# A change to a kernel

A Trainium2 kernel in Tile for eight cores. Each change is traced through the code before it is run; then its result is given, and at the end why.

## The inputs

From the reference program:

~~~python
D_MODEL = 1024
BATCH = 1
SEQ = 256
DEPTH = 2
HEAD_DIM = 64
ATT_WIDTH = D_MODEL // 2
ATT_HEADS = ATT_WIDTH // HEAD_DIM
SG_WIDTH = D_MODEL // 4
SG_GROUPS = 4
SG_GROUP_DIM = SG_WIDTH // SG_GROUPS
CONV_WIDTH = D_MODEL // 4
MIX_WIDTH = ATT_WIDTH + SG_WIDTH + CONV_WIDTH
Q_OFF = 0
K_OFF = Q_OFF + ATT_WIDTH
V_OFF = K_OFF + ATT_WIDTH
SGU_OFF = V_OFF + ATT_WIDTH
SGV_OFF = SGU_OFF + SG_WIDTH
CA_OFF = SGV_OFF + SG_WIDTH
CG_OFF = CA_OFF + CONV_WIDTH
IN_COLS = CG_OFF + CONV_WIDTH
MOBA_BLOCK = 256
MOBA_TOPK = 3
Q_CHUNK = 128
SG_CHUNK = 128
CONV_TAPS = 31
ROPE_THETA = 10000.0
N_EXPERTS = 16
N_EXPERT_GROUPS = 4
EXPERTS_PER_GROUP = N_EXPERTS // N_EXPERT_GROUPS
TOP_K = 2
D_EXPERT = D_MODEL // 2
LN_EPS = 1e-5
NEG = -1e30
DEEPNORM_ALPHA = (2.0 * DEPTH) ** 0.25
DEEPNORM_BETA = (8.0 * DEPTH) ** -0.25
kernel_name = "hymba_moba_gmlp_conformer_grouped_moe"
_drawn_inputs = setup_float32
def setup_float32(seed: int = 0) -> dict:
    key = jax.random.key(0)
    ks = jax.random.split(key, 24)
    f32 = jnp.float32
    nrm = lambda k, shape, sc: jax.random.normal(k, shape, f32) * sc
    gain = lambda k, shape: 1.0 + 0.02 * jax.random.normal(k, shape, f32)
    return {
        "x": jax.random.normal(ks[0], (BATCH, SEQ, D_MODEL), f32),
        "ln_in_g": gain(ks[1], (D_MODEL,)),
        "ln_in_b": nrm(ks[2], (D_MODEL,), 0.02),
        "w_in": nrm(ks[3], (DEPTH, D_MODEL, IN_COLS), D_MODEL ** -0.5),
        "w_out": nrm(ks[4], (DEPTH, MIX_WIDTH, D_MODEL), MIX_WIDTH ** -0.5 * DEEPNORM_BETA),
        "sg_ln_g": gain(ks[5], (DEPTH, SG_WIDTH)),
        "sg_ln_b": nrm(ks[6], (DEPTH, SG_WIDTH), 0.02),
        "sg_w": nrm(ks[7], (DEPTH, SG_GROUPS, SG_CHUNK, SG_CHUNK), SG_CHUNK ** -0.5),
        "sg_b": gain(ks[8], (DEPTH, SG_GROUPS, SG_CHUNK)),
        "conv_w": nrm(ks[9], (DEPTH, CONV_TAPS, CONV_WIDTH), CONV_TAPS ** -0.5),
        "conv_b": nrm(ks[10], (DEPTH, CONV_WIDTH), 0.02),
        "conv_ln_g": gain(ks[11], (DEPTH, CONV_WIDTH)),
        "conv_ln_b": nrm(ks[12], (DEPTH, CONV_WIDTH), 0.02),
        "ln_mix_g": gain(ks[13], (DEPTH, D_MODEL)),
        "ln_mix_b": nrm(ks[14], (DEPTH, D_MODEL), 0.02),
        "w_router": nrm(ks[15], (D_MODEL, N_EXPERTS), D_MODEL ** -0.5),
        "router_bias": nrm(ks[16], (N_EXPERTS,), 0.01),
        "w_gate": nrm(ks[17], (DEPTH, N_EXPERTS, D_MODEL, D_EXPERT), D_MODEL ** -0.5),
        "w_up": nrm(ks[18], (DEPTH, N_EXPERTS, D_MODEL, D_EXPERT), D_MODEL ** -0.5),
        "w_down": nrm(ks[19], (DEPTH, N_EXPERTS, D_EXPERT, D_MODEL), D_EXPERT ** -0.5 * DEEPNORM_BETA),
        "ln_ffn_g": gain(ks[20], (DEPTH, D_MODEL)),
        "ln_ffn_b": nrm(ks[21], (DEPTH, D_MODEL), 0.02),
    }
def setup_float32(seed=0):
    import zlib
    import numpy as np
    out = dict(_drawn_inputs(seed))
    spreads = {}
    factors = {'sg_ln_g': 14.596,
     'sg_ln_b': 17.202,
     'sg_b': 4.627,
     'conv_b': 3.012,
     'conv_ln_g': 4.413,
     'conv_ln_b': 8.0}
    for name, (base, spread) in spreads.items():
        noise = np.random.default_rng([zlib.crc32(name.encode()), seed]).standard_normal(out[name].shape)
        drawn = base * np.exp(spread * noise) if base else spread * noise
        out[name] = __import__('jax').numpy.asarray(drawn.astype(out[name].dtype))
    for name, factor in factors.items():
        out[name] = (out[name] * factor).astype(out[name].dtype)
    return out
def setup_inputs():
    return {k: jnp.asarray(v).astype(jnp.bfloat16) for k, v in setup_float32(0).items()}
~~~

## The kernel

This version passes the check below.

~~~python
import numpy as np
import ml_dtypes
from concourse import mybir
import concourse.bass as bass
BF = mybir.dt.bfloat16
F32 = mybir.dt.float32
ALU = mybir.AluOpType
ACTF = mybir.ActivationFunctionType
AX = mybir.AxisListType
GROUPS = [list(range(8))]
ALL = ("core_a", "core_b", "hbm")
ALPHA = float((2.0 * 2) ** 0.25)
EPS = 1e-5
C_GELU = 0.7978845608028654
def input_shard_spec():
    return {
        "x": (None, ALL, None),
        "sg_w": (None, None, ("core_b", "hbm"), None),
        "sg_b": (None, None, ("core_b", "hbm")),
        "w_gate": (None, ALL, None, None),
        "w_up": (None, ALL, None, None),
        "w_down": (None, ALL, None, None),
    }
def _consts():
    bf = ml_dtypes.bfloat16
    ident = np.eye(128, dtype=np.float32)
    ones = np.ones((128, 128), np.float32)
    q = np.arange(128)
    tri = (q[:, None] < q[None, :]).astype(np.float32)
    iota = np.tile(np.arange(1, 129, dtype=np.float32)[None, :], (128, 1))
    cmask = np.where(q[None, :] <= q[:, None], 0.0, -1e30).astype(np.float32)
    cb = np.concatenate([ident, ones / 1024.0, ones / 256.0, ones, cmask, tri, iota], axis=1).astype(bf)
    inv = 10000.0 ** (-np.arange(32, dtype=np.float32) / 32)
    ang = np.arange(256, dtype=np.float32)[:, None] * inv[None, :]
    cos = np.cos(ang).T
    sin = np.sin(ang).T
    c64 = np.concatenate([cos, cos], 0)
    s64 = np.concatenate([-sin, sin], 0)
    rope = np.concatenate(
        [np.concatenate([c64 * 0.125, c64], 0), np.concatenate([s64 * 0.125, s64], 0)], axis=1
    ).astype(np.float32)
    pid, t, hf, c, r, p = np.ogrid[:8, :32, :2, :2, :4, :16]
    m = (c == pid // 4) & (32 * r + 16 * hf + p <= 32 * (pid % 4) + t)
    return cb, rope, m.reshape(256, 256).astype(np.float32).astype(bf)
def kernel(tc, ins, outs):
    nc = tc.nc
    cb_np, rope_np, tril_np = _consts()
    cb_d = nc.inline_tensor(cb_np, name="k_cb")
    rope_d = nc.inline_tensor(rope_np, name="k_rope")
    tril_d = nc.inline_tensor(tril_np, name="k_tril")
    pid = nc.partition_id()
    with (
        tc.sbuf_pool(name="cst", bufs=1) as cp,
        tc.sbuf_pool(name="wts", bufs=1) as wp,
        tc.sbuf_pool(name="act", bufs=1) as ap,
        tc.sbuf_pool(name="tmp", bufs=1) as tp,
        tc.psum_pool(name="ps", bufs=8) as pp,
        tc.manual_schedule(engines={mybir.EngineType.Activation, mybir.EngineType.PE, mybir.EngineType.DVE}),
    ):
        V, S, G, T = nc.vector, nc.scalar, nc.gpsimd, nc.tensor
        def ps(shape, dt=F32):
            return pp.tile(shape, dt, name="ps", tag="ps")
        DEP = mybir.DependencyInfo(mybir.DependencyClass.Sync, mybir.DependencyReason.DATA)
        def load(out, in_, after=None):
            d = nc.sync.dma_start(out=out, in_=in_)
            if after is not None:
                tc.add_manual_dep(d.ins, after.ins.name, DEP, reason="load behind send")
            return d
        x_sb = ap.tile([32, 1024], BF, name="x_sb", tag="ot")
        load(x_sb[:], ins["x"][0])
        cb = cp.tile([128, 896], BF, name="cb")
        load(cb[:], cb_d[:, :])
        ident, o1024, o256, ones, cmask, tri, iota = (cb[:, i * 128 : (i + 1) * 128] for i in range(7))
        pa0 = cp.tile([16, 128], BF, name="pa0")
        load(pa0[0:8, :], ins["ln_in_g"][:].rearrange("(r c) -> r c", c=128))
        load(pa0[8:16, :], ins["ln_in_b"][:].rearrange("(r c) -> r c", c=128))
        pb = cp.tile([124, 128], BF, name="pb")
        load(pb[:], ins["conv_w"][:, :, :].flatten().rearrange("(r c) -> r c", c=128))
        locs = {}
        def load_loc(l, parts, after=None):
            if l not in locs:
                locs[l] = wp.tile([128, 8, 1024], BF, name=f"loc{l}", tag="loc")
            w = ins["w_in"][l].rearrange("(k p) c -> p k c", p=128)
            for i in parts:
                load(locs[l][:, :, i * 256 : (i + 1) * 256], w[:, :, 1536 + i * 256 : 1792 + i * 256], after)
        def load_qkv(l, after=None):
            w = ins["w_in"][l].rearrange("(k p) c -> p k c", p=128)
            qk = wp.tile([128, 8, 2, 64], BF, name=f"qk{l}", tag="qk")
            load(qk[:, :, 0, :], w[:, :, bass.ds(pid * 64, 64)], after)
            load(qk[:, :, 1, :], w[:, :, bass.ds(pid * 64 + 512, 64)], after)
            v = wp.tile([128, 8, 2, 64], BF, name=f"wv{l}", tag="wv")
            load(v[:, :, 0, :], w[:, :, bass.ds(pid * 64 + 1024, 64)], after)
            qs = wp.tile([128, 8, 2, 64], BF, name=f"qs{l}", tag="qs")
            G.tensor_copy(qs[:, :, :, 0:32], qk[:, :, :, 32:64])
            G.tensor_copy(qs[:, :, :, 32:64], qk[:, :, :, 0:32])
            G.tensor_copy(v[:, :, 1, :], v[:, :, 0, :])
            return qk, qs, v
        wos = {}
        def load_out(l, parts, after=None):
            if l not in wos:
                wos[l] = wp.tile([128, 8, 1024], BF, name=f"wo{l}", tag="wo")
            w = ins["w_out"][l].rearrange("(k p) c -> p k c", p=128)
            for i in parts:
                load(wos[l][:, 2 * i : 2 * i + 2, :], w[:, 2 * i : 2 * i + 2, :], after)
        moe = {}
        def load_exp(l, nm, e, after=None):
            key = {"g": "w_gate", "u": "w_up", "d": "w_down"}[nm]
            shp = [128, 4, 1024] if nm == "d" else [128, 8, 512]
            w = wp.tile(shp, BF, name=f"w{nm}{l}{e}", tag=f"wd{e}" if nm == "d" else f"w{nm}{l}{e}")
            src = ins[key][l, e].rearrange("(k p) f -> p k f", p=128)
            n = shp[1] // 2
            for i in range(2):
                load(w[:, i * n : (i + 1) * n, :], src[:, i * n : (i + 1) * n, :], after)
            moe[(l, nm, e)] = w
        qkv = load_qkv(0)
        load_loc(0, (1, 0))
        paA = cp.tile([8, 128], BF, name="paA")
        paB = cp.tile([76, 128], BF, name="paB")
        rw = cp.tile([1, 272], BF, name="rw")
        wr_b = cp.tile([128, 8, 16], BF, name="wr_b")
        sgw = ap.tile([32, 2, 4, 128], BF, name="sgw", tag="fr1")
        tril = cp.tile([32, 256], BF, name="tril")
        rope = cp.tile([128, 2, 256], F32, name="rope")
        off = {}
        r = 0
        for n in ("sg_ln_g", "sg_ln_b", "conv_ln_g", "conv_ln_b", "conv_b", "ln_mix_g", "ln_mix_b", "ln_ffn_g", "ln_ffn_b"):
            off[n] = r
            r += 16 if n.startswith("ln") else 4
        nrow = r
        def load_rows(names, tr):
            for n in names:
                m = 16 if n.startswith("ln") else 4
                o = off[n]
                dst = paA[o : o + m, :] if o < 8 else paB[o - 8 : o - 8 + m, :]
                load(dst, ins[n][:, :].flatten().rearrange("(r c) -> r c", c=128), tr)
        epst = cp.tile([128, 2], F32, name="epst")
        G.memset(epst[:, 0:1], EPS)
        G.memset(epst[:, 1:2], 4 * EPS)
        S.preload_act_table_set("natural_log_exp_and_others")
        def bcast(apx, n):
            return apx.unsqueeze(1).to_broadcast([128, n, apx.shape[-1]])
        class Norm:
            def __init__(self, z, n, ones_ap, gb, nm, eps=0):
                self.z, self.n, self.o, self.nm, self.eps = z, n, ones_ap, nm, eps
                self.g, self.b = (a.unsqueeze(2).to_broadcast([128, n, 32]) for a in gb)
            def squares(self):
                self.zz = tp.tile([128, self.n, 2, 32], BF, name=f"zz{self.nm}")
                V.tensor_copy(self.zz[:, :, 0, :], self.z)
                S.activation(self.zz[:, :, 1, :], self.z, ACTF.Square)
            def sums(self):
                self.st = ps([128, 64])
                for k in range(self.n):
                    T.matmul(self.st[:], self.o, self.zz[:, k].rearrange("p a t -> p (a t)"), start=(k == 0), stop=(k == self.n - 1))
            def rstd(self):
                self.var = tp.tile([128, 32], F32, name=f"var{self.nm}")
                S.activation(self.var[:], self.st[:, 0:32], ACTF.Square)
                V.tensor_tensor(self.var[:], self.st[:, 32:64], self.var[:], op=ALU.subtract)
                S.activation(self.var[:], self.var[:], ACTF.Ln, bias=epst[:, self.eps : self.eps + 1])
                S.activation(self.var[:], self.var[:], ACTF.Exp, scale=-0.5)
            def center(self):
                self.d = tp.tile([128, self.n, 32], F32, name=f"d{self.nm}")
                V.tensor_tensor(self.d[:], self.z, bcast(self.st[:, 0:32], self.n), op=ALU.subtract)
                V.tensor_tensor(self.d[:], self.d[:], self.g, op=ALU.mult)
            def scale(self):
                V.tensor_tensor(self.d[:], self.d[:], bcast(self.var[:], self.n), op=ALU.mult)
            def shift(self, out, eng=None):
                (eng or V).tensor_tensor(out, self.d[:], self.b, op=ALU.add)
        def coll(dst, dst_ap, src_ap, **kw):
            with tc.collective(replica_groups=GROUPS, shared_outs=[dst[:]], sems=1) as cc:
                inc = cc.remote_dma_broadcast_einops(dst_ap, src_ap, remote_sem=cc.sems[0], **kw)
                cc.wait_inc(cc.sems[0], inc, acquire=[dst[:]])
                return cc.last_trigger
        def split(dst_hi, dst_lo, src):
            V.tensor_copy(dst_hi, src)
            V.tensor_tensor(dst_lo, src, dst_hi, op=ALU.subtract)
        pT0 = cp.tile([128, 16], F32, name="pT0")
        tx = ps([128, 8, 32], BF)
        for k in range(8):
            T.transpose(tx[:, k, :], x_sb[:, k * 128 : (k + 1) * 128], ident[0:32, 0:32])
        h_own = ap.tile([128, 8, 32], F32, name="h_own0", tag="h_own")
        hb = ap.tile([128, 8, 32], BF, name="hb0", tag="hb")
        xz = ap.tile([128, 8, 32], F32, name="xz", tag="z")
        V.tensor_copy(xz[:], tx[:])
        ln = Norm(xz[:], 8, o1024, (pT0[:, 0:8], pT0[:, 8:16]), "8")
        ln.squares()
        ln.sums()
        t = ps([128, 16], BF)
        T.transpose(t[:], pa0[:], ident[0:16, 0:16])
        V.tensor_copy(pT0[:], t[:])
        ln.rstd()
        ln.center()
        ln.scale()
        ln.shift(hb[:])
        ln.shift(h_own[:])
        S.preload_act_table_set("exp_and_others")
        cwT = cp.tile([128, 124], F32, name="cwT")
        t = ps([128, 124], BF)
        T.transpose(t[:], pb[:], ident[0:124, 0:124])
        V.tensor_scalar(cwT[:], t[:], 0.5, None, op0=ALU.mult)
        def taps(l, h):
            return cwT[:, l * 62 : (l + 1) * 62].rearrange("p (j h) -> p h j", h=2)[:, h]
        def diag_pool(dg, l, h, step):
            for j in range(0, 31, step):
                m = min(step, 31 - j)
                G.tensor_tensor(
                    dg[:, h, j : j + m, :],
                    ident.unsqueeze(1).to_broadcast([128, m, 128]),
                    taps(l, h)[:, j : j + m].unsqueeze(2).to_broadcast([128, m, 128]),
                    op=ALU.mult,
                )
        def diag_dve(dg, l, h):
            for j in range(31):
                V.tensor_scalar(dg[:, h, j, :], ident, taps(l, h)[:, j : j + 1], None, op0=ALU.mult)
        diag = wp.tile([128, 2, 31, 128], BF, name="dg0", tag="dg")
        pT = cp.tile([128, 96], F32, name="pT")
        wrg = cp.tile([128, 2, 8, 16], F32, name="wrg")
        gwb = cp.tile([32, 4, 16], F32, name="gwb")
        rbias = cp.tile([32, 16], F32, name="rbias")
        wsT = cp.tile([128, 2, 4, 2, 32], BF, name="wsT")
        nident = cp.tile([32, 32], F32, name="nident")
        def prm(name, l, n=8):
            return pT[:, off[name] + n * l : off[name] + n * l + n]
        def prepare_rows(pa, o, n):
            t = ps([128, 96], BF)
            T.transpose(t[:, 0:n], pa[:], ident[0:n, 0:n])
            V.tensor_copy(pT[:, o : o + n], t[:, 0:n])
        def prepare_mixer():
            sgm = ap.tile([32, 8, 256], BF, name="sgm", tag="fs0")
            sgv = sgw[:].rearrange("t l g (r h p) -> t (l g) h r p", h=2, p=16)
            for h in range(2):
                for c in range(2):
                    o = h * 128 + c * 64
                    G.tensor_tensor(
                        sgm[:, :, o : o + 64].rearrange("t a (r p) -> t a r p", p=16),
                        sgv[:, :, h],
                        tril[:, o : o + 64].rearrange("t (r p) -> t r p", p=16).unsqueeze(1).to_broadcast([32, 8, 4, 16]),
                        op=ALU.mult,
                    )
            t = ps([128, 16, 32], BF)
            for a in range(8):
                for h in range(2):
                    T.transpose(t[:, a * 2 + h, :], sgm[:, a, h * 128 : (h + 1) * 128], ident[0:32, 0:32])
            S.activation(wsT[:], t[:].rearrange("p (l g h) t -> p l g h t", l=2, g=4), ACTF.Copy)
        def prepare_router():
            onef = cp.tile([128, 32], F32, name="onef")
            G.memset(onef[:], 1.0)
            G.tensor_scalar(nident[:], ident[0:32, 0:32], -1.0, None, op0=ALU.mult)
            wsum = cp.tile([128, 4, 16], F32, name="wsum")
            wrx = tp.tile([128, 8, 16], F32, name="wrx")
            for l in range(2):
                V.tensor_tensor(wrg[:, l], wr_b[:], prm("ln_mix_g", l).unsqueeze(2).to_broadcast([128, 8, 16]), op=ALU.mult)
                V.tensor_reduce(wsum[:, l, :], wrg[:, l].rearrange("p k e -> p e k"), axis=AX.X, op=ALU.add)
                V.tensor_tensor(wrx[:], wr_b[:], prm("ln_mix_b", l).unsqueeze(2).to_broadcast([128, 8, 16]), op=ALU.mult)
                V.tensor_reduce(wsum[:, 2 + l, :], wrx[:].rearrange("p k e -> p e k"), axis=AX.X, op=ALU.add)
            t = ps([32, 80])
            T.matmul(t[:, 0:64], onef[:], wsum[:].rearrange("p a e -> p (a e)"), start=True, stop=True)
            T.matmul(t[:, 64:80], ones[0:1, 0:32], rw[:, 0:16], start=True, stop=True)
            V.tensor_copy(gwb[:].rearrange("p a e -> p (a e)"), t[:, 0:64])
            V.tensor_scalar(rbias[:], t[:, 64:80], 0.5, None, op0=ALU.add)
        Hp = cp.tile([128, 8, 8, 32], BF, name="Hp")
        gr = cp.tile([128, 9, 2, 2, 32], BF, name="gr")
        G.memset(gr[:, 0], 0.0)
        def gather_h(hb):
            return coll(Hp, Hp[:].rearrange("p r k t -> p r (k t)"), hb[:].rearrange("p k t -> p (k t)"), repeat="R p f -> S p R f")
        for l in range(2):
            tr = gather_h(hb)
            if l == 0:
                load_loc(0, (2, 3), tr)
                load(rope[:], rope_d[:, :].rearrange("p (a t) -> p a t", a=2), tr)
                load_rows(("sg_ln_g", "sg_ln_b"), tr)
                load(sgw[:], ins["sg_w"][:, :, :, :].rearrange("l g t s -> t l g s"), tr)
                load(tril[:], tril_d[bass.ds(pid * 32, 32), :], tr)
                load_out(0, (2,), tr)
            else:
                load_exp(1, "g", 0, tr)
            qk, qs, wv = qkv
            loc = locs[l]
            hl = ap.tile([128, 8, 2, 32], BF, name="hl", tag="hl")
            S.activation(hl[:, :, 0, :], h_own[:], ACTF.Copy)
            V.tensor_tensor(hl[:, :, 1, :], h_own[:], hb[:], op=ALU.subtract)
            if l == 0:
                diag_pool(diag, 0, 0, 8)
                diag_dve(diag, 0, 1)
            def own_cols(base):
                p = ps([128, 4, 2, 32])
                for m in range(4):
                    for k in range(8):
                        T.matmul(p[:, m].rearrange("p a t -> p (a t)"), loc[:, k, base + m * 128 : base + (m + 1) * 128], hl[:, k].rearrange("p a t -> p (a t)"), start=(k == 0), stop=(k == 7))
                return p
            def join(nm, p):
                o = ap.tile([128, 4, 32], F32, name=nm, tag=nm)
                V.tensor_copy(o[:], p[:, :, 1, :])
                V.tensor_tensor(o[:], o[:], p[:, :, 0, :], op=ALU.add)
                return o
            uv = join("uv", own_cols(0))
            pga = own_cols(512)
            gs1 = tp.tile([128, 4, 32], F32, name="gs1")
            S.activation(gs1[:], uv[:], ACTF.Square)
            V.tensor_scalar(gs1[:], gs1[:], 0.044715, 1.0, op0=ALU.mult, op1=ALU.add)
            V.tensor_tensor(gs1[:], gs1[:], uv[:], op=ALU.mult)
            ga_ = join("ga_", pga)
            tg = ap.tile([128, 2, 32], F32, name="tg", tag="tg")
            S.activation(tg[:], ga_[:, 2:4, :], ACTF.Tanh, scale=0.5)
            S.activation(gs1[:], gs1[:], ACTF.Tanh, scale=C_GELU)
            S.preload_act_table_set("natural_log_exp_and_others")
            glu = ap.tile([128, 2, 32], F32, name="glu", tag="glu")
            V.scalar_tensor_tensor(glu[:], tg[:], 1.0, ga_[:, 0:2, :], op0=ALU.add, op1=ALU.mult)
            gs_ = ap.tile([128, 2, 2, 32], BF, name="gs_", tag="gs_")
            split(gs_[:, :, 0, :], gs_[:, :, 1, :], glu[:])
            tr = coll(gr, gr[:, 1:9].rearrange("p r a b t -> p r (a b t)"), gs_[:].rearrange("p a b t -> p (a b t)"), repeat="R p f -> S p R f")
            if l == 0:
                load(wr_b[:], ins["w_router"][:, :].rearrange("(k p) e -> p k e", p=128), tr)
                load(rw[:, 0:16], ins["router_bias"][:].unsqueeze(0), tr)
                load_out(0, (3,), tr)
                load_rows(("conv_ln_g", "conv_ln_b", "conv_b", "ln_mix_g", "ln_mix_b", "ln_ffn_g", "ln_ffn_b"), tr)
                load(rw[:, 16:272], ins["sg_b"][:, :, :].flatten().unsqueeze(0), tr)
                load_out(0, (0, 1), tr)
            else:
                load_exp(1, "u", 0, tr)
            guv = ap.tile([128, 4, 32], F32, name="guv", tag="guv")
            V.scalar_tensor_tensor(guv[:], gs1[:], 1.0, uv[:], op0=ALU.add, op1=ALU.mult)
            pqk = ps([128, 2, 256])
            for s_, w_ in ((0, qk), (1, qs)):
                for k in range(8):
                    T.matmul(pqk[:, s_, :], w_[:, k].rearrange("p a c -> p (a c)"), Hp[:, :, k, :], start=(k == 0), stop=(k == 7))
            pv = ps([128, 256])
            for k in range(8):
                T.matmul(pv[:], wv[:, k].rearrange("p a c -> p (a c)"), Hp[:, :, k, :], start=(k == 0), stop=(k == 7))
            if l == 0:
                prepare_rows(paA, 0, 8)
            lnv = Norm(guv[:, 2:4, :], 2, o256, (prm("sg_ln_g", l, 2), prm("sg_ln_b", l, 2)), "v", eps=1)
            lnv.squares()
            lnv.sums()
            rt = ap.tile([128, 2, 256], F32, name="rt", tag="rt")
            V.tensor_tensor(rt[:], pqk[:], rope[:], op=ALU.mult)
            vT = ap.tile([128, 256], BF, name="vT", tag="vT")
            S.activation(vT[:], pv[:], ACTF.Copy)
            qT = ap.tile([64, 256], BF, name="qT", tag="qT")
            kT = ap.tile([64, 256], BF, name="kT", tag="kT")
            V.tensor_tensor(qT[:], rt[0:64, 0, :], rt[0:64, 1, :], op=ALU.add)
            V.tensor_tensor(kT[:], rt[64:128, 0, :], rt[64:128, 1, :], op=ALU.add)
            lnv.rstd()
            lnv.center()
            sc = ps([128, 384])
            T.matmul(sc[:, 0:128], ident, cmask, start=True, stop=False)
            T.matmul(sc[:, 0:128], qT[:, 0:128], kT[:, 0:128], start=False, stop=True)
            T.matmul(sc[:, 256:384], ident, cmask, start=True, stop=False)
            T.matmul(sc[:, 256:384], qT[:, 128:256], kT[:, 128:256], start=False, stop=True)
            T.matmul(sc[:, 128:256], qT[:, 128:256], kT[:, 0:128], start=True, stop=True)
            lnv.scale()
            vn = ap.tile([128, 2, 32], F32, name="vn", tag="vn")
            lnv.shift(vn[:])
            vhl = ap.tile([128, 2, 2, 32], BF, name="vhl", tag="vhl")
            split(vhl[:, 0], vhl[:, 1], vn[:])
            gw = ap.tile([128, 2, 2, 64], BF, name="gw", tag="gw")
            G.tensor_copy(gw[:, :, :, 32:64], gs_[:])
            V.tensor_copy(gw[:, :, :, 0:32], gr[:, bass.ds(pid, 1)].rearrange("p o a b t -> p (o a) b t"))
            nm = tp.tile([128, 2], F32, name="nm")
            V.tensor_reduce(nm[:, 0:1], sc[:, 0:128], axis=AX.X, op=ALU.max, negate=True)
            V.tensor_reduce(nm[:, 1:2], sc[:, 128:384], axis=AX.X, op=ALU.max, negate=True)
            cv = ps([128, 2, 2, 32])
            def conv(h):
                for j in range(31):
                    T.matmul(cv[:, h], diag[:, h, j, :], gw[:, h, :, 2 + j : 34 + j], start=(j == 0), stop=(j == 30))
            conv(0)
            pvt = ps([128, 2, 128], BF)
            for a in range(2):
                T.transpose(pvt[:, a, :], vT[:, a * 128 : (a + 1) * 128], ident)
            vtp = ps([32, 2, 256], BF)
            for a in range(2):
                for h in range(2):
                    T.transpose(vtp[:, a, h * 128 : (h + 1) * 128], vhl[:, a, h, :], ident)
            conv(1)
            P = ap.tile([128, 384], BF, name="P", tag="P")
            sm = tp.tile([128, 2], F32, name="sm")
            S.activation(P[:, 0:128], sc[:, 0:128], ACTF.Exp, bias=nm[:, 0:1], accum_out=sm[:, 0:1])
            S.activation(P[:, 128:384], sc[:, 128:384], ACTF.Exp, bias=nm[:, 1:2], accum_out=sm[:, 1:2])
            vh = ap.tile([32, 2, 256], BF, name="vh", tag="vh")
            V.tensor_copy(vh[:], vtp[:])
            va = ap.tile([128, 2, 2, 256], BF, name="va", tag="fr0")
            tr = coll(va, va[:].rearrange("p h a c -> p h (a c)"), vh[:].rearrange("p a c -> p (a c)"), repeat="R (h p) f -> S (R p) h f", sizes={"h": 2, "p": 16})
            vd = ap.tile([128, 2, 128], BF, name="vd", tag="vd")
            S.activation(vd[:], pvt[:], ACTF.Copy)
            rc = tp.tile([128, 2], F32, name="rc")
            V.reciprocal(rc[:], sm[:])
            V.tensor_scalar(P[:, 0:128], P[:, 0:128], rc[:, 0:1], None, op0=ALU.mult)
            V.tensor_scalar(P[:, 128:384], P[:, 128:384], rc[:, 1:2], None, op0=ALU.mult)
            if l == 0:
                prepare_rows(paB, 8, nrow - 8)
            zc = ap.tile([128, 2, 32], F32, name="zc", tag="zc")
            V.tensor_tensor(zc[:], cv[:, :, 0, :], prm("conv_b", l, 2).unsqueeze(2).to_broadcast([128, 2, 32]), op=ALU.add)
            V.tensor_tensor(zc[:], cv[:, :, 1, :], zc[:], op=ALU.add)
            lnc = Norm(zc[:], 2, o256, (prm("conv_ln_g", l, 2), prm("conv_ln_b", l, 2)), "c")
            lnc.squares()
            ptp = ps([128, 384], BF)
            for i in range(3):
                T.transpose(ptp[:, i * 128 : (i + 1) * 128], P[:, i * 128 : (i + 1) * 128], ident)
            lnc.sums()
            PT = ap.tile([128, 384], BF, name="PT", tag="PT")
            V.tensor_copy(PT[:], ptp[:])
            yp = ps([128, 256])
            T.matmul(yp[:, 0:128], vd[:, 0, :], PT[:, 0:128], start=True, stop=True)
            T.matmul(yp[:, 128:256], vd[:, 0, :], PT[:, 128:256], start=True, stop=False)
            T.matmul(yp[:, 128:256], vd[:, 1, :], PT[:, 256:384], start=False, stop=True)
            ya = ap.tile([128, 8, 32], BF, name="ya", tag="ya")
            S.activation(ya[:].rearrange("p s t -> p (s t)"), yp[:], ACTF.Copy)
            yr = ap.tile([128, 8, 32], BF, name="yr", tag="yr")
            tr = coll(yr, yr[:], ya[:], rearrange="R p S f -> S p R f")
            if l == 0:
                load_exp(0, "g", 0, tr)
                load_exp(0, "u", 0, tr)
                load_exp(0, "g", 1, tr)
                load_exp(0, "u", 1, tr)
            else:
                load_exp(1, "g", 1, tr)
                load_exp(1, "u", 1, tr)
                load_exp(1, "d", 0, tr)
            yh = ap.tile([128, 4, 2, 32], BF, name="yh", tag="yh")
            lnc.rstd()
            lnc.center()
            lnc.scale()
            hc = ap.tile([128, 2, 32], F32, name="hc", tag="hc")
            lnc.shift(hc[:])
            th = ap.tile([128, 2, 32], F32, name="th", tag="th")
            S.activation(th[:], hc[:], ACTF.Exp, scale=-1.0)
            V.tensor_scalar(th[:], th[:], 1.0, None, op0=ALU.add)
            V.reciprocal(th[:], th[:])
            V.tensor_tensor(th[:], th[:], hc[:], op=ALU.mult)
            split(yh[:, 2:4, 0, :], yh[:, 2:4, 1, :], th[:])
            if l == 0:
                prepare_mixer()
                prepare_router()
            ysf = ap.tile([128, 2, 32], F32, name="ysf", tag="ysf")
            pm = [ps([128, 32]) for _ in range(2)]
            for g in range(4):
                o = pm[g // 2][(g % 2) * 64 : (g % 2) * 64 + 64, :]
                T.matmul(o, ones[0:1, 0:64], rw[:, 16 + l * 128 + g * 32 : 48 + l * 128 + g * 32], start=True, stop=False)
                for i in range(4):
                    T.matmul(o, va[:, i // 2, i % 2, g * 64 : (g + 1) * 64], wsT[:, l, g, i // 2, :], start=False, stop=(i == 3))
            for h in range(2):
                V.scalar_tensor_tensor(ysf[:, h, :], pm[h][:], 0.5, guv[:, h, :], op0=ALU.mult, op1=ALU.mult)
            split(yh[:, 0:2, 0, :], yh[:, 0:2, 1, :], ysf[:])
            wo = wos[l]
            mx = ps([128, 8, 2, 32])
            yt = ap.tile([128, 4, 32], BF, name="yt", tag="yt")
            yrv = yr[:].rearrange("p (i b) t -> p i b t", b=2)
            V.tensor_copy(yt[0:64], yrv[0:64, :, 0, :])
            V.tensor_copy(yt[64:128], yrv[64:128, :, 1, :])
            for i in (2, 3):
                for d in range(8):
                    T.matmul(mx[:, d].rearrange("p a t -> p (a t)"), wo[:, 4 + i, d * 128 : (d + 1) * 128], yh[:, i].rearrange("p a t -> p (a t)"), start=(i == 2 and d == 0), stop=False, skip_group_check=True)
            for d in range(8):
                for i in range(4):
                    T.matmul(mx[:, d, 0, :], wo[:, i, d * 128 : (d + 1) * 128], yt[:, i, :], start=False, stop=False, skip_group_check=True)
            for i in (0, 1):
                for d in range(8):
                    T.matmul(mx[:, d].rearrange("p a t -> p (a t)"), wo[:, 4 + i, d * 128 : (d + 1) * 128], yh[:, i].rearrange("p a t -> p (a t)"), start=False, stop=(i == 1 and d == 7), skip_group_check=True)
            z = ap.tile([128, 8, 32], F32, name="z", tag="z")
            V.scalar_tensor_tensor(z[:], h_own[:], ALPHA, mx[:, :, 0, :], op0=ALU.mult, op1=ALU.add)
            V.tensor_tensor(z[:], z[:], mx[:, :, 1, :], op=ALU.add)
            h_mid = ap.tile([128, 8, 32], F32, name="h_mid", tag="h_mid")
            hmb = ap.tile([128, 8, 32], BF, name="hmb", tag="hb")
            ln = Norm(z[:], 8, o1024, (prm("ln_mix_g", l), prm("ln_mix_b", l)), "8")
            ln.squares()
            pr = ps([32, 16])
            for k in range(8):
                T.matmul(pr[:], z[:, k, :], wrg[:, l, k, :], start=(k == 0), stop=(k == 7))
            ln.sums()
            ln.rstd()
            S.preload_act_table_set("exp_and_others")
            ln.center()
            junk = tp.tile([32, 32], F32, name="junk")
            mt = tp.tile([32, 2], F32, name="mt")
            V.scalar_tensor_tensor(junk[:], ln.st[0:32, 0:32], 1.0, ident[0:32, 0:32], op0=ALU.mult, op1=ALU.mult, accum_out=mt[:, 0:1])
            lg = tp.tile([32, 16], F32, name="lg")
            V.scalar_tensor_tensor(lg[:], gwb[:, l, :], mt[:, 0:1], pr[:], op0=ALU.mult, op1=ALU.subtract)
            V.scalar_tensor_tensor(junk[:], ln.var[0:32, :], 1.0, nident[:], op0=ALU.mult, op1=ALU.mult, accum_out=mt[:, 1:2])
            ln.scale()
            V.scalar_tensor_tensor(lg[:], lg[:], mt[:, 1:2], gwb[:, 2 + l, :], op0=ALU.mult, op1=ALU.add)
            ln.shift(hmb[:])
            sg = tp.tile([32, 16], F32, name="sg")
            S.activation(sg[:], lg[:], ACTF.Tanh, scale=0.5)
            bi = tp.tile([32, 16], F32, name="bi")
            V.scalar_tensor_tensor(bi[:], sg[:], 0.5, rbias[:], op0=ALU.mult, op1=ALU.add)
            htm = ap.tile([32, 1040], BF, name="htm", tag="htm")
            tps = ps([32, 1024], BF)
            for k in range(8):
                T.transpose(tps[:, k * 128 : (k + 1) * 128], hmb[:, k, :], ident)
            S.activation(htm[:, 0:512], tps[:, 0:512], ACTF.Copy)
            S.activation(htm[:, 512:1024], tps[:, 512:1024], ACTF.Copy)
            V.tensor_scalar(sg[:], sg[:], 0.5, 0.5, op0=ALU.mult, op1=ALU.add)
            b4 = bi[:].rearrange("p (g e) -> p g e", e=4)
            pr6 = tp.tile([32, 4, 6], F32, name="pr6")
            b22 = bi[:].rearrange("p (g a b) -> p g a b", a=2, b=2)
            V.tensor_tensor(pr6[:, :, 0:2], b4[:, :, 0:2], b4[:, :, 2:4], op=ALU.add)
            V.tensor_tensor(pr6[:, :, 2:4], b22[:, :, :, 0], b22[:, :, :, 1], op=ALU.add)
            V.tensor_tensor(pr6[:, :, 4:5], b4[:, :, 0:1], b4[:, :, 3:4], op=ALU.add)
            V.tensor_tensor(pr6[:, :, 5:6], b4[:, :, 1:2], b4[:, :, 2:3], op=ALU.add)
            gs = tp.tile([32, 4], F32, name="gs")
            V.tensor_reduce(gs[:], pr6[:], axis=AX.X, op=ALU.max)
            gm = tp.tile([32, 1], F32, name="gm")
            V.tensor_reduce(gm[:], gs[:], axis=AX.X, op=ALU.max)
            pen = tp.tile([32, 4], F32, name="pen")
            V.tensor_scalar(pen[:], gs[:], gm[:], -1e9, op0=ALU.is_lt, op1=ALU.mult)
            mb = tp.tile([32, 16], F32, name="mb")
            V.tensor_tensor(mb[:].rearrange("p (g e) -> p g e", e=4), b4, pen[:].unsqueeze(2).to_broadcast([32, 4, 4]), op=ALU.add)
            m8 = tp.tile([32, 8], F32, name="m8")
            V.max(out=m8[:], in_=mb[:])
            ga = tp.tile([32, 16], F32, name="ga")
            gsum = tp.tile([32, 1], F32, name="gsum")
            V.scalar_tensor_tensor(ga[:], mb[:], m8[:, 1:2], sg[:], op0=ALU.is_ge, op1=ALU.mult, accum_out=gsum[:])
            V.reciprocal(gsum[:], gsum[:])
            V.tensor_scalar(htm[:, 1024:1040], ga[:], gsum[:], 0.5, op0=ALU.mult, op1=ALU.mult)
            Ht = ap.tile([128, 2, 1040], BF, name="Ht", tag="Ht")
            tr = coll(Ht, Ht[:], htm[:], repeat="R (h p) f -> S (R p) h f", sizes={"h": 2, "p": 16})
            if l == 0:
                load_exp(0, "d", 0, tr)
                load_exp(0, "d", 1, tr)
                load_loc(1, (1, 0, 2, 3), tr)
                qkv = load_qkv(1, tr)
                load_out(1, (2, 3), tr)
            else:
                load_exp(1, "d", 1, tr)
            ln.shift(h_mid[:])
            gall = Ht[:, :, bass.ds(pid * 2 + 1024, 2)]
            mk = tp.tile([128, 2, 2], BF, name="mk")
            V.tensor_scalar(mk[:], gall, 0.0, None, op0=ALU.not_equal)
            gsel = tp.tile([128, 2, 2], F32, name="gsel")
            V.tensor_copy(gsel[:], gall)
            pp_ = ps([128, 2, 2])
            T.matmul(pp_[:].rearrange("p c e -> p (c e)"), tri, mk[:].rearrange("p c e -> p (c e)"), start=True, stop=False, skip_group_check=True)
            T.matmul(pp_[:, 1, :], ones, mk[:, 0, :], start=False, stop=True, skip_group_check=True)
            pos = tp.tile([128, 4], F32, name="pos")
            V.scalar_tensor_tensor(pos[:], pp_[:].rearrange("p c e -> p (c e)"), 1.0, mk[:].rearrange("p c e -> p (c e)"), op0=ALU.add, op1=ALU.mult)
            Sl = ap.tile([128, 2, 2, 64], BF, name="Sl", tag="Sl")
            V.tensor_tensor(
                Sl[:].rearrange("p c e s -> p (c e) s"),
                iota[:, 0:64].unsqueeze(1).to_broadcast([128, 4, 64]),
                pos[:].unsqueeze(2).to_broadcast([128, 4, 64]),
                op=ALU.is_equal,
            )
            Sg = ap.tile([128, 2, 2, 64], BF, name="Sg", tag="Sg")
            G.tensor_tensor(
                Sg[:].rearrange("p c e s -> p (c e) s"),
                Sl[:].rearrange("p c e s -> p (c e) s"),
                gsel[:].rearrange("p c e -> p (c e)").unsqueeze(2).to_broadcast([128, 4, 64]),
                op=ALU.mult,
            )
            X = ap.tile([128, 8, 128], BF, name="X", tag="fs0")
            for hf in range(2):
                pX = ps([128, 4, 128])
                for k in range(4):
                    for c in range(2):
                        T.matmul(pX[:, k, :], Ht[:, c, (hf * 4 + k) * 128 : (hf * 4 + k + 1) * 128], Sl[:, c].rearrange("p e s -> p (e s)"), start=(c == 0), stop=(c == 1))
                if hf == 0:
                    V.tensor_copy(X[:, 0:4, :], pX[:])
                else:
                    S.activation(X[:, 4:8, :], pX[:], ACTF.Copy)
            acts = ap.tile([128, 2, 4, 64], BF, name="acts", tag="acts")
            def gate_up(e):
                pg, pu = (ps([128, 4, 64]) for _ in range(2))
                for p, w_ in ((pg, moe[(l, "g", e)]), (pu, moe[(l, "u", e)])):
                    for m in range(4):
                        for k in range(8):
                            T.matmul(p[:, m, :], w_[:, k, m * 128 : (m + 1) * 128], X[:, k, e * 64 : (e + 1) * 64], start=(k == 0), stop=(k == 7))
                tt = tp.tile([128, 4, 64], F32, name="tt")
                S.activation(tt[:], pg[:], ACTF.Tanh, scale=0.5)
                V.scalar_tensor_tensor(tt[:], tt[:], 1.0, pg[:], op0=ALU.add, op1=ALU.mult)
                V.tensor_tensor(acts[:, e], tt[:], pu[:], op=ALU.mult)
            gate_up(0)
            gate_up(1)
            S.preload_act_table_set("natural_log_exp_and_others")
            SgT = ap.tile([128, 256], BF, name="SgT", tag="SgT")
            pst = ps([128, 2, 128], BF)
            for c in range(2):
                T.transpose(pst[:, c, :], Sg[:, c].rearrange("p e s -> p (e s)"), ident)
            V.tensor_copy(SgT[:].rearrange("p (r c q) -> p c r q", c=2, q=16), pst[:].rearrange("p c (r q) -> p c r q", q=16))
            Y = ap.tile([128, 1024], BF, name="Y", tag="rt")
            for n in range(2):
                pY = ps([128, 512])
                for m in range(4):
                    for e in range(2):
                        T.matmul(pY[e * 64 : (e + 1) * 64, :], acts[:, e, m, :], moe[(l, "d", e)][:, m, n * 512 : (n + 1) * 512], start=(m == 0), stop=(m == 3))
                if n == 0:
                    V.tensor_copy(Y[:, 0:512], pY[:])
                else:
                    S.activation(Y[:, 512:1024], pY[:], ACTF.Copy)
            frs = []
            for hf in range(2):
                fs = ap.tile([128, 8, 4, 32], BF, name=f"fs{hf}", tag=f"fs{hf}")
                for d in (0, 2):
                    po = ps([128, 2, 256])
                    for i in range(2):
                        dd = hf * 4 + d + i
                        T.matmul(po[:, i, :], Y[:, dd * 128 : (dd + 1) * 128], SgT[:], start=True, stop=True)
                    src = po[:].rearrange("p d (s t) -> p s d t", s=8)
                    if d == 0:
                        V.tensor_copy(fs[:, :, 0:2, :], src)
                    else:
                        S.activation(fs[:, :, 2:4, :], src, ACTF.Copy)
                fr = ap.tile([128, 8, 128], BF, name=f"fr{hf}", tag=f"fr{hf}")
                tr = coll(fr, fr[:], fs[:].rearrange("p s k t -> p s (k t)"), rearrange="R p S f -> S p R f")
                frs.append(fr)
            if l == 0:
                diag = wp.tile([128, 2, 31, 128], BF, name="dg1", tag="dg")
                diag_pool(diag, 1, 0, 4)
                diag_pool(diag, 1, 1, 4)
            if l == 0:
                load_out(1, (0, 1), tr)
            pf = ps([128, 8, 32])
            for hf in range(2):
                for r_ in range(8):
                    T.matmul(pf[:, hf * 4 : hf * 4 + 4, :].rearrange("p k t -> p (k t)"), ident, frs[hf][:, r_, :], start=(r_ == 0), stop=(r_ == 7))
            z2 = ap.tile([128, 8, 32], F32, name="z2", tag="z")
            V.scalar_tensor_tensor(z2[:], h_mid[:], ALPHA, pf[:], op0=ALU.mult, op1=ALU.add)
            h_own = ap.tile([128, 8, 32], F32, name="h_own", tag="h_own")
            hb = ap.tile([128, 8, 32], BF, name="hb", tag="hb")
            ln = Norm(z2[:], 8, o1024, (prm("ln_ffn_g", l), prm("ln_ffn_b", l)), "8")
            ln.squares()
            ln.sums()
            ln.rstd()
            S.preload_act_table_set("exp_and_others")
            ln.center()
            ln.scale()
            ln.shift(hb[:])
            if l == 0:
                ln.shift(h_own[:])
        ot = ap.tile([32, 1024], BF, name="ot", tag="ot")
        for hf in range(2):
            pt = ps([32, 512], BF)
            for k in range(4):
                T.transpose(pt[:, k * 128 : (k + 1) * 128], hb[:, hf * 4 + k, :], ident)
            if hf == 0:
                V.tensor_copy(ot[:, 0:512], pt[:])
            else:
                S.activation(ot[:, 512:1024], pt[:], ACTF.Copy)
        og = wp.tile([32, 8, 1024], BF, name="og", tag="wo")
        coll(og, og[:], ot[:], repeat="R p f -> S p R f")
        nc.sync.dma_start(out=outs[0][0].rearrange("(r p) d -> p r d", p=32), in_=og[:])
~~~

## The check

Each version is built for the chip and then run in the instruction-level simulator with its race detector on. The run must end, and the outputs must be finite and agree with the reference within bounds. A version can fail by a data race, a semaphore race, a deadlock, NaN or inf, wrong values, a read of memory that it has not written, or a refusal by the build. The simulator fills memory that was never written with NaN and refuses most reads of bytes that still belong to an earlier tile. Tile gives a tile its slot at its first write; tiles of one tag take their slots in the order in which the code first writes them, while other ready work may be reordered; a deadlock over slots is found when the kernel is built. The race detector takes semaphore waits and drains, with what follows from them, as order. Queue order serves between TensorE's matmuls and transposes, except in the row-tile case below; on another engine it does not order a compute instruction's write after an earlier compute instruction's read, whatever the distance. It also counts as data races, when nothing orders them, two engines on one PSUM bank and 32-partition quadrant, reads included; two matmuls from different row tiles of one tiling mode into one bank and quadrant; and two Pool instructions in which different Q7 cores both read or both write the same 16 partitions, the cores being counted from each operand's start partition. A wait on an engine's compute instruction covers its earlier compute instructions. Most reads of SBUF or PSUM bytes last written under another tensor's name are refused, padding included.

## Change 1, to the kernel above

~~~diff
--- before.py
+++ after.py
@@ -4,6 +4,7 @@
 import concourse.bass as bass
 BF = mybir.dt.bfloat16
 F32 = mybir.dt.float32
+I32 = mybir.dt.int32
 ALU = mybir.AluOpType
 ACTF = mybir.ActivationFunctionType
 AX = mybir.AxisListType
@@ -225,7 +226,7 @@
             T.transpose(t[:, 0:n], pa[:], ident[0:n, 0:n])
             V.tensor_copy(pT[:, o : o + n], t[:, 0:n])
         def prepare_mixer():
-            sgm = ap.tile([32, 8, 256], BF, name="sgm", tag="fs0")
+            sgm = ap.tile([32, 8, 256], BF, name="sgm", tag="fs")
             sgv = sgw[:].rearrange("t l g (r h p) -> t (l g) h r p", h=2, p=16)
             for h in range(2):
                 for c in range(2):
@@ -532,75 +533,99 @@
             T.matmul(pp_[:, 1, :], ones, mk[:, 0, :], start=False, stop=True, skip_group_check=True)
             pos = tp.tile([128, 4], F32, name="pos")
             V.scalar_tensor_tensor(pos[:], pp_[:].rearrange("p c e -> p (c e)"), 1.0, mk[:].rearrange("p c e -> p (c e)"), op0=ALU.add, op1=ALU.mult)
-            Sl = ap.tile([128, 2, 2, 64], BF, name="Sl", tag="Sl")
-            V.tensor_tensor(
-                Sl[:].rearrange("p c e s -> p (c e) s"),
-                iota[:, 0:64].unsqueeze(1).to_broadcast([128, 4, 64]),
-                pos[:].unsqueeze(2).to_broadcast([128, 4, 64]),
-                op=ALU.is_equal,
-            )
-            Sg = ap.tile([128, 2, 2, 64], BF, name="Sg", tag="Sg")
-            G.tensor_tensor(
-                Sg[:].rearrange("p c e s -> p (c e) s"),
-                Sl[:].rearrange("p c e s -> p (c e) s"),
-                gsel[:].rearrange("p c e -> p (c e)").unsqueeze(2).to_broadcast([128, 4, 64]),
-                op=ALU.mult,
-            )
-            X = ap.tile([128, 8, 128], BF, name="X", tag="fs0")
-            for hf in range(2):
-                pX = ps([128, 4, 128])
-                for k in range(4):
+            pcnt = ps([1, 2])
+            T.matmul(pcnt[:], ones[:, 0:1], mk[:, 0, :], start=True, stop=False)
+            T.matmul(pcnt[:], ones[:, 0:1], mk[:, 1, :], start=False, stop=True)
+            cnt = tp.tile([1, 1], I32, name="cnt")
+            def gather(p):
+                ps_ = pos
+                if p:
+                    ps_ = tp.tile([128, 4], F32, name="posp")
+                    V.tensor_scalar(ps_[:], pos[:], -64.0 * p, None, op0=ALU.add)
+                Sl = ap.tile([128, 2, 2, 64], BF, name="Sl", tag=f"Sl{min(p, 1)}")
+                V.tensor_tensor(
+                    Sl[:].rearrange("p c e s -> p (c e) s"),
+                    iota[:, 0:64].unsqueeze(1).to_broadcast([128, 4, 64]),
+                    ps_[:].unsqueeze(2).to_broadcast([128, 4, 64]),
+                    op=ALU.is_equal,
+                )
+                if p == 0:
+                    V.tensor_reduce(cnt[:], pcnt[:], axis=AX.X, op=ALU.max)
+                X = ap.tile([128, 8, 128], BF, name="X", tag=f"X{min(p, 1)}")
+                for hf in range(2):
+                    pX = ps([128, 4, 128])
+                    for k in range(4):
+                        for c in range(2):
+                            T.matmul(pX[:, k, :], Ht[:, c, (hf * 4 + k) * 128 : (hf * 4 + k + 1) * 128], Sl[:, c].rearrange("p e s -> p (e s)"), start=(c == 0), stop=(c == 1))
+                    if hf == 0:
+                        V.tensor_copy(X[:, 0:4, :], pX[:])
+                    else:
+                        S.activation(X[:, 4:8, :], pX[:], ACTF.Copy)
+                return Sl, X
+            fs = ap.tile([128, 8, 8, 32], BF, name="fs", tag="fs")
+            def experts(npass, first):
+                po = [None] * 4
+                for p in range(npass):
+                    Sl, X = first if p == 0 else gather(p)
+                    acts = ap.tile([128, 2, 4, 64], BF, name="acts", tag="acts")
+                    Sg = ap.tile([128, 2, 2, 64], BF, name="Sg", tag="Sg")
+                    V.tensor_tensor(
+                        Sg[:].rearrange("p c e s -> p (c e) s"),
+                        Sl[:].rearrange("p c e s -> p (c e) s"),
+                        gsel[:].rearrange("p c e -> p (c e)").unsqueeze(2).to_broadcast([128, 4, 64]),
+                        op=ALU.mult,
+                    )
+                    for e in range(2):
+                        pg, pu = (ps([128, 4, 64]) for _ in range(2))
+                        for q_, w_ in ((pg, moe[(l, "g", e)]), (pu, moe[(l, "u", e)])):
+                            for m in range(4):
+                                for k in range(8):
+                                    T.matmul(q_[:, m, :], w_[:, k, m * 128 : (m + 1) * 128], X[:, k, e * 64 : (e + 1) * 64], start=(k == 0), stop=(k == 7))
+                        tt = tp.tile([128, 4, 64], F32, name="tt")
+                        S.activation(tt[:], pg[:], ACTF.Tanh, scale=0.5)
+                        V.scalar_tensor_tensor(tt[:], tt[:], 1.0, pg[:], op0=ALU.add, op1=ALU.mult)
+                        V.tensor_tensor(acts[:, e], tt[:], pu[:], op=ALU.mult)
+                    if p == npass - 1:
+                        S.preload_act_table_set("natural_log_exp_and_others")
+                    SgT = ap.tile([128, 256], BF, name="SgT", tag="SgT")
+                    pst = ps([128, 2, 128], BF)
                     for c in range(2):
-                        T.matmul(pX[:, k, :], Ht[:, c, (hf * 4 + k) * 128 : (hf * 4 + k + 1) * 128], Sl[:, c].rearrange("p e s -> p (e s)"), start=(c == 0), stop=(c == 1))
-                if hf == 0:
-                    V.tensor_copy(X[:, 0:4, :], pX[:])
-                else:
-                    S.activation(X[:, 4:8, :], pX[:], ACTF.Copy)
-            acts = ap.tile([128, 2, 4, 64], BF, name="acts", tag="acts")
-            def gate_up(e):
-                pg, pu = (ps([128, 4, 64]) for _ in range(2))
-                for p, w_ in ((pg, moe[(l, "g", e)]), (pu, moe[(l, "u", e)])):
-                    for m in range(4):
-                        for k in range(8):
-                            T.matmul(p[:, m, :], w_[:, k, m * 128 : (m + 1) * 128], X[:, k, e * 64 : (e + 1) * 64], start=(k == 0), stop=(k == 7))
-                tt = tp.tile([128, 4, 64], F32, name="tt")
-                S.activation(tt[:], pg[:], ACTF.Tanh, scale=0.5)
-                V.scalar_tensor_tensor(tt[:], tt[:], 1.0, pg[:], op0=ALU.add, op1=ALU.mult)
-                V.tensor_tensor(acts[:, e], tt[:], pu[:], op=ALU.mult)
-            gate_up(0)
-            gate_up(1)
-            S.preload_act_table_set("natural_log_exp_and_others")
-            SgT = ap.tile([128, 256], BF, name="SgT", tag="SgT")
-            pst = ps([128, 2, 128], BF)
-            for c in range(2):
-                T.transpose(pst[:, c, :], Sg[:, c].rearrange("p e s -> p (e s)"), ident)
-            V.tensor_copy(SgT[:].rearrange("p (r c q) -> p c r q", c=2, q=16), pst[:].rearrange("p c (r q) -> p c r q", q=16))
-            Y = ap.tile([128, 1024], BF, name="Y", tag="rt")
-            for n in range(2):
-                pY = ps([128, 512])
-                for m in range(4):
-                    for e in range(2):
-                        T.matmul(pY[e * 64 : (e + 1) * 64, :], acts[:, e, m, :], moe[(l, "d", e)][:, m, n * 512 : (n + 1) * 512], start=(m == 0), stop=(m == 3))
-                if n == 0:
-                    V.tensor_copy(Y[:, 0:512], pY[:])
-                else:
-                    S.activation(Y[:, 512:1024], pY[:], ACTF.Copy)
-            frs = []
-            for hf in range(2):
-                fs = ap.tile([128, 8, 4, 32], BF, name=f"fs{hf}", tag=f"fs{hf}")
-                for d in (0, 2):
-                    po = ps([128, 2, 256])
-                    for i in range(2):
-                        dd = hf * 4 + d + i
-                        T.matmul(po[:, i, :], Y[:, dd * 128 : (dd + 1) * 128], SgT[:], start=True, stop=True)
-                    src = po[:].rearrange("p d (s t) -> p s d t", s=8)
-                    if d == 0:
-                        V.tensor_copy(fs[:, :, 0:2, :], src)
+                        T.transpose(pst[:, c, :], Sg[:, c].rearrange("p e s -> p (e s)"), ident)
+                    V.tensor_copy(SgT[:].rearrange("p (r c q) -> p c r q", c=2, q=16), pst[:].rearrange("p c (r q) -> p c r q", q=16))
+                    Y = ap.tile([128, 1024], BF, name="Y", tag="rt")
+                    for n in range(2):
+                        pY = ps([128, 512])
+                        for m in range(4):
+                            for e in range(2):
+                                T.matmul(pY[e * 64 : (e + 1) * 64, :], acts[:, e, m, :], moe[(l, "d", e)][:, m, n * 512 : (n + 1) * 512], start=(m == 0), stop=(m == 3))
+                        if n == 0:
+                            V.tensor_copy(Y[:, 0:512], pY[:])
+                        else:
+                            S.activation(Y[:, 512:1024], pY[:], ACTF.Copy)
+                    for j in range(4):
+                        if p == 0:
+                            po[j] = ps([128, 2, 256])
+                        for i in range(2):
+                            dd = j * 2 + i
+                            T.matmul(po[j][:, i, :], Y[:, dd * 128 : (dd + 1) * 128], SgT[:], start=(p == 0 and i == 0), stop=(p == npass - 1 and i == 1), skip_group_check=True)
+                for j in range(4):
+                    src = po[j][:].rearrange("p d (s t) -> p s d t", s=8)
+                    if j % 2 == 0:
+                        V.tensor_copy(fs[:, :, 2 * j : 2 * j + 2, :], src)
                     else:
-                        S.activation(fs[:, :, 2:4, :], src, ACTF.Copy)
-                fr = ap.tile([128, 8, 128], BF, name=f"fr{hf}", tag=f"fr{hf}")
-                tr = coll(fr, fr[:], fs[:].rearrange("p s k t -> p s (k t)"), rearrange="R p S f -> S p R f")
-                frs.append(fr)
+                        S.activation(fs[:, :, 2 * j : 2 * j + 2, :], src, ACTF.Copy)
+            first = gather(0)
+            ET = mybir.EngineType
+            nmax = nc.values_load(cnt[0:1, 0:1], engines=(ET.PE, ET.Activation, ET.DVE), min_val=0, max_val=256)
+            with tc.If(nmax <= 64) as few:
+                experts(1, first)
+            with few.Else():
+                with tc.If(nmax <= 128) as some:
+                    experts(2, first)
+                with some.Else():
+                    experts(4, first)
+            fr = ap.tile([128, 8, 256], BF, name="fr", tag="fr0")
+            tr = coll(fr, fr[:], fs[:].rearrange("p s k t -> p s (k t)"), rearrange="R p S f -> S p R f")
             if l == 0:
                 diag = wp.tile([128, 2, 31, 128], BF, name="dg1", tag="dg")
                 diag_pool(diag, 1, 0, 4)
@@ -608,9 +633,8 @@
             if l == 0:
                 load_out(1, (0, 1), tr)
             pf = ps([128, 8, 32])
-            for hf in range(2):
-                for r_ in range(8):
-                    T.matmul(pf[:, hf * 4 : hf * 4 + 4, :].rearrange("p k t -> p (k t)"), ident, frs[hf][:, r_, :], start=(r_ == 0), stop=(r_ == 7))
+            for r_ in range(8):
+                T.matmul(pf[:].rearrange("p k t -> p (k t)"), ident, fr[:, r_, :], start=(r_ == 0), stop=(r_ == 7))
             z2 = ap.tile([128, 8, 32], F32, name="z2", tag="z")
             V.scalar_tensor_tensor(z2[:], h_mid[:], ALPHA, pf[:], op0=ALU.mult, op1=ALU.add)
             h_own = ap.tile([128, 8, 32], F32, name="h_own", tag="h_own")
~~~

### Trace

1. The diff in order.
 - `I32` is added.
 - `sgm` moves from tag `fs0` to `fs`.
 - `pcnt` (one PSUM bank, [1,2]) and `cnt` ([1,1] int32) are new.
 - `gather(p)` builds `Sl` (tags `Sl0`/`Sl1`) and `X` (tags `X0`/`X1`, formerly in `fs0`).
 - One `fs` [128,8,8,32] replaces `fs0`/`fs1`.
 - `experts(npass, first)` holds the gate/up, down and scatter work, with four `po` banks accumulating over passes. `Sg` moves from Pool to DVE.
 - `values_load` feeds a nested `tc.If` with 1, 2 or 4 passes.
 - One collective into `fr` (tag `fr0`, [128,8,256]) replaces two, and `pf` sums eight matmuls of 256 columns.

2. Count. `T.matmul(pcnt[:], ones[:, 0:1], mk[:, 0, :], start=True, stop=False)` contracts 128 partitions with M=1, N=2; the second matmul adds chunk 1. Both write the same two columns of one bank, so the group is ordinary. The result is the token count of each local expert, an integer of at most 256, exact in fp32. `V.tensor_reduce(cnt[:], pcnt[:], axis=AX.X, op=ALU.max)` reads one PSUM input and writes SBUF. It is a maximum, not a sum, so an int32 output loses nothing. `cnt` is written in `gather(0)`, and `first = gather(0)` stands before `values_load`, so the register read follows a write of those four bytes under that name.

3. Does the slot arithmetic hold over passes? `pos` is the rank 1..count, or 0 when unselected. Pass 0 matches `iota` 1..64. Pass 1 uses pos−64: rank 65 gives 1, rank 128 gives 64, unselected gives −64 and matches nothing. Pass 3 subtracts 192, so rank 256 gives 64. The branches cover counts ≤64, ≤128 and ≤256, which is every count. `Sl` zeroes tokens outside the window and `Sg` multiplies the same `Sl`, so each token is counted in one pass only.

4. `po` accumulation. A tile is [128,2,256] fp32, 2048 bytes, exactly one bank. For `npass` 1: i=0 carries `start=True`, which by the Trainium skill's PSUM page clears the bits of the whole bank on the written quadrants; i=1 has `start=False`, finds its columns clear and overwrites. For `npass` 4, p=1 onward: no start at all, bits set on both halves, so both add. The last matmul, p=3, i=1, carries the stop. No other group shares those banks, since each tile takes a whole bank. The half-bank pattern gives the right sums.

5. Can eight banks run dry? During p=0 the transients `pg`,`pu` (two pairs), `pst` and two `pY` come first, then four `po` are written. At p=1, four are held and four remain for `pX` (two), then `pg`,`pu`, `pg`,`pu`, `pst`, `pY`, `pY`. Each transient's last reader (a DVE or ACT copy or product) needs nothing from a later bank. At the `pg`,`pu` of e=1 at most four are live and `pst` waits on `tt`'s readers, which are free to run. `po` is released after its final copy, which depends only on the last pass. No cycle appears.

6. Bank conflicts at the exit: `po[0]` and `po[2]` are read by DVE, `po[1]` and `po[3]` by ACT, in different banks. `pg` is read by ACT then DVE, as tracked dependencies. `pY` uses output partitions 0–63 and 64–127, with all K=128: these are column tiles, not row tiles.

7. Does work inside the branches use an engine outside the three that load the register? `gather` and `experts` use only V, S and T. `Sg`, formerly `G.tensor_tensor`, is now `V.tensor_tensor`; `Sl` bf16 and `gsel` fp32 both lie in SBUF at start partition 0, so the two inputs share a quadrant. No DMA or collective is issued in a branch. The list `(ET.PE, ET.Activation, ET.DVE)` matches. Different cores may take different branches, but the collective comes after, outside them, so all cores meet it.

8. Waits crossing the branches. `moe` loads are issued before the If, on SP; their first reads fall inside. The `fs` writers in every branch must follow the preceding reader of that slot (`sgm`'s transposes in layer 0, the sent collective in layer 1), and the collective must follow the writers of whichever branch ran. No semaphore is hand-written here; Tile emits them and balances them across branches. The printed lines show no producer inside a branch that would be skipped while a reader outside needs it: all three branches write all of `fs` (columns 0–7 in j=0..3), and nothing else from them is read later.

9. Activation tables. Tanh needs `exp_and_others`, active at entry since the preload after the mixing norm's `rstd`. Each branch preloads the logarithm set once, after its last Tanh (`p == npass - 1`). `gather`'s Copy is present in every set. At the join all three paths hold the logarithm set, as the next `rstd` requires.

10. Slots. `X0` and `Sl0` stay live until p=0 of whichever branch runs; passes 1–3 use `X1`, `Sl1`, `posp`, single slots whose previous readers are earlier matmuls and the `Sg` product of the same branch. The old shared tag `fs0`, where `X` preceded `fs0`, is gone. That matters: `fs` is now written while later passes still make `X`, and it no longer contends with it. `Y` on `rt` comes after `rt`'s readers, long finished.

11. Collective shape. `fs[:].rearrange("p s k t -> p s (k t)")` gives [128,8,256], and `fr` is [128,8,256]; `pf` is [128,8,32], 256 columns. Index dd=2j+i is k, matching `fs[:, :, 2j:2j+2, :]` and `z2`'s layout. Tag `fr0` earlier held `va`, read in the mixer before; the collective names `shared_outs=[dst[:]]`. `sgw` alone keeps `fr1`. Eight matmuls form one group in one bank.

12. Space. `fr0` grows 2048, `X0`/`X1` add 4096, `Sl1` adds 512, and `fs1` gives back 2048: about 4.5 KiB. The weights are 136,704 bytes, constants about 16.4 KB, activations about 43.1 KB, temporaries about 6 KB: near 202 KB against about 212,800. The margin is about 10 KB, more than 5 KiB.

13. Weighing. Every arithmetic, bank and slot question closes. The riskiest new access is `fs`, written in one of three runtime branches and read by the collective; the complete writes in all branches and Tile's own synchronisation close it. The residual doubt is how the conditional combines with manual scheduling, which no printed line decides. The forecast is a pass.

Verdict before the run: it passes the check (chance of passing: 70 in 100).

### Result

The version passed the check.

## Why change 1 passed

A near version deadlocked:

~~~text
concourse.bass_interp.DeadlockException: Deadlock detected!
Tile Sl_1245 (needed by I-1246, InstTensorTensor from kernel.py::546) is waiting for a slot of tag 'Sl' (without tag= or offset=, a tile's tag is its name) of pool 'act' (bufs=1); all of that tag's slots are held by Sl_838.
If the tiles on a line above must be live at the same time, raise bufs= for their tag or give some of them another tag.
Core 0, ins I-1249, InstMatmult from kernel.py::559 deadlocked waiting for instruction I-1246, InstTensorTensor from kernel.py::546 to complete in instruction I-1249
[cut]
~~~

From that version to this one:

~~~diff
--- before.py
+++ after.py
@@ -543,5 +543,5 @@
                     ps_ = tp.tile([128, 4], F32, name="posp")
                     V.tensor_scalar(ps_[:], pos[:], -64.0 * p, None, op0=ALU.add)
-                Sl = ap.tile([128, 2, 2, 64], BF, name="Sl", tag="Sl")
+                Sl = ap.tile([128, 2, 2, 64], BF, name="Sl", tag=f"Sl{min(p, 1)}")
                 V.tensor_tensor(
                     Sl[:].rearrange("p c e s -> p (c e) s"),
@@ -552,5 +552,5 @@
                 if p == 0:
                     V.tensor_reduce(cnt[:], pcnt[:], axis=AX.X, op=ALU.max)
-                X = ap.tile([128, 8, 128], BF, name="X", tag="X")
+                X = ap.tile([128, 8, 128], BF, name="X", tag=f"X{min(p, 1)}")
                 for hf in range(2):
                     pX = ps([128, 4, 128])
~~~

`first = gather(0)` makes one `Sl` and one `X`, and all three arms, `experts(1, first)`, `experts(2, first)` and `experts(4, first)`, read them. Both are written before the outer `If` and read inside it, so their slots are given back only when that `If` ends. The two-pass arm, inside it, makes new tiles by `gather(1)`.

The near version had one tag per name, `tag="Sl"` and `tag="X"`, with `bufs=1`. Its message says that `Sl_1245` waits for the slot held by `Sl_838`. The message names no arm, but the repair parts only pass 0 from the later passes, so `Sl_838` is a `gather(0)` tile and `Sl_1245` one of a later pass; the first of these in the code is `gather(1)` in the two-pass arm. The slot it needs is not freed before the outer `If` ends, and the build finds that cycle.

Here `tag=f"Sl{min(p, 1)}"` and `tag=f"X{min(p, 1)}"` give pass 0 its own slot. Every tile on `Sl1` or `X1` is read only within its own pass of one arm, so its last reader precedes the next first write. The near version stopped at `Sl`; a stop at `X` alone was not run. The check gives the order of first writes and says that a deadlock over slots is found at the build; that a slot is held until all of its tile's readers are done is Tile's release rule, and the message shows the two at work.

On a chip. No chip run of this version is shown, and a pass in the simulator leaves that open.

The trace in hindsight. Step 10 decided it, but for part of the reason. Its "stay live until p=0 of whichever branch runs" is false: `first` is written before the outer `If` and read inside it, so the slot is held until that `If` ends. "previous readers are earlier matmuls and the `Sg` product of the same branch" fails at p=1 of the four-pass arm, where the previous readers of `Sl1` and `X1` stand in the two-pass arm. "`fs` is now written while later passes still make `X`" is false: the copies into `fs` follow the pass loop.

Step 8's claim that Tile balances semaphores across branches, and step 13's doubt about the conditional under manual scheduling, rested on no printed line. The pass settles them for the arms that ran.

To carry over. When a tile made before a Tile `If` is read in any of its arms, hold its slot to the end of the `If`, and check that no arm, the last included, first writes another tile of that tag with `bufs=1`.
